# A change to a kernel

A Trainium2 kernel in Tile for eight cores. Each change is traced through the code before it is run; then its result is given, and at the end why.

## The inputs

From the reference program:

~~~python
D_MODEL = 1024
BATCH = 1
SEQ = 512
DEPTH = 2
CHUNK = 64
D_MIX = D_MODEL
D_CONV = D_MIX // 2
D_POOL = D_MIX - D_CONV
CONV_HEADS = 8
CONV_WIDTH = 31
POOL_WINDOWS = (2, 4, 8, 16)
N_POOL_GROUPS = len(POOL_WINDOWS)
POOL_GROUP = D_POOL // N_POOL_GROUPS
D_IN = 2 * D_CONV + D_POOL
PEER_HEADS = 8
N_KEYS = 128
N_EXPERTS = N_KEYS * N_KEYS
D_KEY = 256
D_HALF = D_KEY // 2
PEER_TOPK = 16
PEER_BLOCK = 128
EPS = 1e-6
kernel_name = "hybrid_conv_pool_peer_encoder"
_drawn_inputs = setup_float32
def setup_float32(seed: int = 0) -> dict:
    key = jax.random.key(0)
    ks = jax.random.split(key, 24)
    f32 = jnp.float32
    D = D_MODEL
    def nrm(k, shape, scale):
        return jax.random.normal(k, shape, f32) * scale
    return {
        "x": nrm(ks[0], (BATCH, SEQ, D), 1.0),
        "c": nrm(ks[1], (BATCH, D), 1.0),
        "w_ada": nrm(ks[2], (DEPTH, D, 6 * D), 0.5 * D ** -0.5),
        "b_ada": nrm(ks[3], (DEPTH, 6 * D), 0.02),
        "norm1_g": 1.0 + nrm(ks[4], (DEPTH, D), 0.05),
        "norm2_g": 1.0 + nrm(ks[5], (DEPTH, D), 0.05),
        "w_in": nrm(ks[6], (DEPTH, D, D_IN), D ** -0.5),
        "w_out": nrm(ks[7], (DEPTH, D_MIX, D), D_MIX ** -0.5),
        "conv_w": nrm(ks[8], (DEPTH, CONV_WIDTH, D_CONV), CONV_WIDTH ** -0.5),
        "conv_b": nrm(ks[9], (DEPTH, D_CONV), 0.02),
        "conv_ln_g": 1.0 + nrm(ks[10], (DEPTH, D_CONV), 0.05),
        "conv_ln_b": nrm(ks[11], (DEPTH, D_CONV), 0.02),
        "pool_w": nrm(ks[12], (DEPTH, N_POOL_GROUPS, POOL_GROUP, POOL_GROUP), POOL_GROUP ** -0.5),
        "pool_b": nrm(ks[13], (DEPTH, N_POOL_GROUPS, POOL_GROUP), 0.02),
        "pool_scale": 1.0 + nrm(ks[14], (DEPTH, D_POOL), 0.1),
        "peer_wq": nrm(ks[15], (DEPTH, D, PEER_HEADS * D_KEY), D ** -0.5),
        "peer_keys": nrm(ks[16], (DEPTH, PEER_HEADS, 2, N_KEYS, D_HALF), D_HALF ** -0.5),
        "peer_u": nrm(ks[17], (DEPTH, N_EXPERTS, D), D ** -0.5),
        "peer_v": nrm(ks[18], (DEPTH, N_EXPERTS, D), (PEER_HEADS * PEER_TOPK) ** -0.5),
        "final_g": 1.0 + nrm(ks[19], (D,), 0.05),
    }
def setup_float32(seed=0):
    import zlib
    import numpy as np
    out = dict(_drawn_inputs(seed))
    spreads = {}
    factors = {'norm1_g': 3.355,
     'norm2_g': 8.0,
     'conv_b': 8.0,
     'conv_ln_g': 5.498,
     'conv_ln_b': 8.0,
     'pool_b': 8.0,
     'peer_wq': 2.858,
     'peer_keys': 2.828,
     'peer_u': 3.158,
     'peer_v': 2.842}
    for name, (base, spread) in spreads.items():
        noise = np.random.default_rng([zlib.crc32(name.encode()), seed]).standard_normal(out[name].shape)
        drawn = base * np.exp(spread * noise) if base else spread * noise
        out[name] = __import__('jax').numpy.asarray(drawn.astype(out[name].dtype))
    for name, factor in factors.items():
        out[name] = (out[name] * factor).astype(out[name].dtype)
    return out
def setup_inputs():
    return {k: jnp.asarray(v).astype(jnp.bfloat16) for k, v in setup_float32(0).items()}
~~~

## The kernel

This version passes the check below. Parts that the changes do not touch are left out, as marked.

~~~python
from contextlib import contextmanager
import numpy as np
import concourse.bass as bass
from concourse import mybir
from concourse.kernels.custom_comms.mesh import tile_mesh_allgather_device, tile_mesh_alltoall_device
AF = mybir.ActivationFunctionType
ALU = mybir.AluOpType
AX = mybir.AxisListType
F32 = mybir.dt.float32
BF = mybir.dt.bfloat16
F16 = mybir.dt.float16
U32 = mybir.dt.uint32
I32 = mybir.dt.int32
GROUPS = [list(range(8))]
EPS = 1e-6
LAG = 2
CORES = ("core_a", "core_b", "hbm")
def input_shard_spec():
    return {
        "w_ada": (None, None, CORES),
        "b_ada": (None, CORES),
        "conv_w": (None, None, CORES),
        "conv_b": (None, CORES),
        "pool_w": (None, ("core_a", "core_b"), None, "hbm"),
        "pool_b": (None, ("core_a", "core_b"), "hbm"),
        "pool_scale": (None, CORES),
        "peer_u": (None, CORES, None),
        "peer_v": (None, CORES, None),
    }
def _core_table():
    t = np.zeros((8, 128, 24), np.float32)
    for r in range(8):
        g = r // 2
        w = 2 << g
        t[r, :, 0:4] = [1.0, float(g >= 1), float(g >= 2), float(g >= 3)]
        t[r, :, 4] = 1.0 / w
        t[r, :, 8:24] = 1.0 / np.minimum(np.arange(16) + 1.0, float(w))
    return t.reshape(8 * 128, 24)
def kernel(tc, ins, outs):
    nc = tc.nc
    P = nc.gpsimd
    out = outs[0]
    with tc.sbuf_pool(name="sb", bufs=1) as sb, tc.psum_pool(name="ps", bufs=1) as ps:
        def st(shape, dt, name, tag=None, bufs=None):
            kw = {}
            if tag is not None:
                kw["tag"] = tag
            if bufs is not None:
                kw["bufs"] = bufs
            return sb.tile(shape, dt, name=name, **kw)
        def pt(shape, dt, name, tag, bufs):
            return ps.tile(shape, dt, name=name, tag=tag, bufs=bufs)
        def gather(o, i, pat="R p f -> S p R f"):
            tile_mesh_allgather_device(tc, o, i, pat, replica_groups=GROUPS)
        def a2a(o, i):
            tile_mesh_alltoall_device(tc, o, i, replica_groups=GROUPS)
        def after(a, b):
            info = mybir.DependencyInfo(mybir.DependencyClass.NoSync, mybir.DependencyReason.DATA)
            tc.add_manual_dep(a.ins, b.ins.name, info, reason="order")
        class Ordered:
            def __init__(self):
                self.prev = None
            def _next(self, i):
                if self.prev is not None:
                    after(i, self.prev)
                self.prev = i
                return i
            def matmul(self, *a, **k):
                return self._next(nc.tensor.matmul(*a, **k))
            def transpose(self, *a, **k):
                return self._next(nc.tensor.transpose(*a, **k))
        T = Ordered()
        class Gated:
            def __init__(self, eng):
                self.eng = eng
                self.behind = []
            def __getattr__(self, name):
                f = getattr(self.eng, name)
                def call(*a, **k):
                    i = f(*a, **k)
                    for b in self.behind:
                        after(i, b)
                    return i
                return call
        V, S = Gated(nc.vector), Gated(nc.scalar)
        @contextmanager
        def gate(v, s=None):
            V.behind.append(v)
            if s is not None:
                S.behind.append(s)
            yield
            V.behind.pop()
            if s is not None:
                S.behind.pop()
        def hold(ap, n=1):
            w = nc.sync.dma_start(out=seen[0:1, 128 - n:128], in_=ap.bitcast(BF))
            after(w, loads_i[-1])
            loads_i.append(w)
        loads = []
        seen = st([1, 128], BF, "seen")
        def load(dst, src):
            i = nc.sync.dma_start(out=dst, in_=src)
            if loads_i:
                after(i, loads_i[-1])
            if len(loads) >= LAG:
                info = mybir.DependencyInfo(mybir.DependencyClass.Sync, mybir.DependencyReason.DATA)
                tc.add_manual_dep(i.ins, loads[-LAG].ins.name, info, reason="pace")
            loads_i.append(i)
            loads.append(i)
        loads_i = []
        table = nc.inline_tensor(_core_table())
        pid = nc.sync.partition_id()
        rowa = st([64, 128], BF, "rowa")
        rows = st([128, 128], BF, "rows")
        R_C, R_B, R_N1 = 0, 8, 32
        R_N2, R_FG, R_LG, R_LB, R_CB, R_PB, R_PS = 0, 16, 32, 48, 64, 66, 68
        V.memset(rowa[:], 0.0)
        V.memset(rows[:], 0.0)
        xin = st([64, 1024], BF, "xin", tag="oh", bufs=3)
        nc.sync.dma_start(out=rowa[R_C:R_C + 8, :], in_=ins["c"].rearrange("o (b p) -> (o b) p", p=128))
        nc.sync.dma_start(out=rowa[R_B:R_B + 12, :], in_=ins["b_ada"].rearrange("l (b p) -> (l b) p", p=128))
        nc.scalar.dma_start(out=rowa[R_N1:R_N1 + 16, :], in_=ins["norm1_g"].rearrange("l (b p) -> (l b) p", p=128))
        wada = {}
        def load_wada(l):
            wada[l] = []
            n = 2 if l == 0 else 4
            for h in range(n):
                k = 8 // n
                w = st([128, k, 768], BF, f"wada{l}{h}", tag="aw" if l == 0 else "u", bufs=3)
                load(w[:], ins["w_ada"][l, 128 * k * h:128 * k * (h + 1), :].rearrange("(k p) n -> p k n", p=128))
                wada[l] += [w[:, i] for i in range(k)]
        load_wada(0)
        for c in range(2):
            nc.sync.dma_start(out=xin[32 * c:32 * c + 32, :], in_=ins["x"][0, bass.ds(pid * 32 + 256 * c, 32), :])
        cws = {}
        for l in range(2):
            cws[l] = st([32, 128], BF, f"cw{l}")
            V.memset(cws[l][:], 0.0)
        for h in range(2):
            nc.scalar.dma_start(out=cws[0][0:31, 64 * h:64 * h + 64], in_=ins["conv_w"][0])
        coret = st([128, 24], F32, "coret")
        def load_small():
            nc.sync.dma_start(out=coret[:], in_=table[bass.ds(pid * 128, 128), :])
            for h in range(2):
                nc.sync.dma_start(out=rows[R_LG:R_LG + 16, 64 * h:64 * h + 64], in_=ins["conv_ln_g"].rearrange("l (b p) -> (l b) p", p=64))
                nc.sync.dma_start(out=rows[R_LB:R_LB + 16, 64 * h:64 * h + 64], in_=ins["conv_ln_b"].rearrange("l (b p) -> (l b) p", p=64))
            nc.sync.dma_start(out=rows[R_CB:R_CB + 2, 0:64], in_=ins["conv_b"][:, :])
            nc.sync.dma_start(out=rows[R_PB:R_PB + 2, 0:64], in_=ins["pool_b"].rearrange("l g p -> l (g p)"))
            nc.sync.dma_start(out=rows[R_PS:R_PS + 2, 0:64], in_=ins["pool_scale"][:, :])
            nc.sync.dma_start(out=rows[R_N2:R_N2 + 16, :], in_=ins["norm2_g"].rearrange("l (b p) -> (l b) p", p=128))
            nc.sync.dma_start(out=rows[R_FG:R_FG + 8, :], in_=ins["final_g"].rearrange("(b p) -> b p", p=128))
            for h in range(2):
                nc.sync.dma_start(out=cws[1][0:31, 64 * h:64 * h + 64], in_=ins["conv_w"][1])
        iotaf = st([128, 128], F32, "iotaf", tag="m", bufs=10)
        P.iota(iotaf[:], pattern=[[1, 128]], base=0, channel_multiplier=-1, allow_small_or_imprecise_dtypes=True)
        idb = st([128, 128], BF, "idb")
        V.tensor_scalar(out=idb[:], in0=iotaf[:], scalar1=0.0, scalar2=None, op0=ALU.is_equal)
        idh = st([128, 128], F16, "idh")
        V.tensor_scalar(out=idh[:], in0=iotaf[:], scalar1=0.0, scalar2=None, op0=ALU.is_equal)
        id2 = st([128, 64], BF, "id2")
        V.tensor_tensor(out=id2[:], in0=idb[:, 0:64], in1=idb[:, 64:128], op=ALU.add)
        ones = st([128, 128], F32, "ones")
        V.memset(ones[:], 1.0 / 1024)
        epsr = st([1, 128], F32, "epsr")
        V.memset(epsr[:], EPS)
        one1 = st([1, 64], F32, "one1")
        V.memset(one1[:], 1.0)
        ones5 = st([128, 128], F32, "ones5")
        V.memset(ones5[:], 0.0)
        for h in range(2):
            V.memset(ones5[64 * h:64 * h + 64, 64 * h:64 * h + 64], 1.0 / 512)
        iotae = st([128, 128, 16], F16, "iotae")
        iotak = st([128, 16, 16], F16, "iotak")
        P.iota(iotak[:], pattern=[[1, 16], [0, 16]], base=0, channel_multiplier=0, allow_small_or_imprecise_dtypes=True)
        vps = pt([128, 512], BF, "vps", "pG", 1)
        T.transpose(vps[:, 0:64], rowa[:], idb[0:64, 0:64])
        veca = st([128, 64], F32, "veca")
        V.tensor_copy(out=veca[:], in_=vps[:, 0:64])
        xps = pt([128, 1024], BF, "xps", "pT", 1)
        for b in range(8):
            T.transpose(xps[:, 64 * b:64 * b + 64], xin[:, 128 * b:128 * b + 128], idb[0:64, 0:64])
        xv = xps[:, 0:512].rearrange("p (b t) -> p b t", t=64)
        xs = {}
        for c in range(2):
            xs[0, c] = st([128, 8, 32], F32, f"xT{c}", tag="x", bufs=4)
            V.tensor_copy(out=xs[0, c][:], in_=xv[:, :, 32 * c:32 * c + 32])
        vec = st([128, 128], F32, "vec")
        def late_vecs():
            vp2 = pt([128, 512], BF, "vp2", "pG", 1)
            T.transpose(vp2[:, 0:128], rows[:], idb[:])
            V.tensor_copy(out=vec[:], in_=vp2[:, 0:128])
        cth = st([128, 8], F32, "cth")
        S.activation(cth[:], veca[:, R_C:R_C + 8], AF.Tanh, scale=0.5)
        cond = st([128, 8], F32, "cond")
        V.scalar_tensor_tensor(out=cond[:], in0=cth[:], scalar=1.0, in1=veca[:, R_C:R_C + 8], op0=ALU.add, op1=ALU.mult)
        condb = st([128, 8, 2], F16, "condb")
        V.tensor_copy(out=condb[:, :, 0], in_=cond[:])
        V.tensor_tensor(out=condb[:, :, 1], in0=cond[:], in1=condb[:, :, 0], op=ALU.subtract)
        mods = {}
        last = {}
        made = {}
        def make_mod(l):
            mp = pt([128, 512], F32, f"mp{l}", "pM", 1)
            for k in range(8):
                for cb in range(6):
                    last[f"mod{l}"] = T.matmul(mp[:, 2 * cb:2 * cb + 2], lhsT=wada[l][k][:, 128 * cb:128 * cb + 128], rhs=condb[:, k, :], start=(k == 0 and cb == 0), stop=(k == 7 and cb == 5))
                if k == 5:
                    yield
            mpc = st([128, 12], F32, f"mpc{l}")
            V.tensor_copy(out=mpc[:], in_=mp[:, 0:12])
            m6 = st([128, 6], F32, f"m6{l}")
            mv = mpc[:].rearrange("p (a b) -> p a b", b=2)
            V.tensor_tensor(out=m6[:], in0=mv[:, :, 0], in1=mv[:, :, 1], op=ALU.add)
            V.scalar_tensor_tensor(out=m6[:], in0=m6[:], scalar=0.5, in1=veca[:, R_B + 6 * l:R_B + 6 * l + 6], op0=ALU.mult, op1=ALU.add)
            mg = st([128, 8, 6], F32, f"mg{l}")
            made[l] = m6
            yield
            gather(mg[:], m6[:])
            mods[l] = m = st([128, 48], F32, f"mod{l}")
            src = mg[:].rearrange("p a b -> p (a b)")
            V.scalar_tensor_tensor(out=m[:, 8:16], in0=src[:, 8:16], scalar=1.0, in1=veca[:, R_N1 + 8 * l:R_N1 + 8 * l + 8], op0=ALU.add, op1=ALU.mult)
            V.tensor_copy(out=m[:, 0:8], in_=src[:, 0:8])
            yield src
        def finish_mod(l, src):
            m = mods[l]
            V.tensor_copy(out=m[:, 24:32], in_=src[:, 24:32])
            V.tensor_copy(out=m[:, 40:48], in_=src[:, 40:48])
            V.scalar_tensor_tensor(out=m[:, 32:40], in0=src[:, 32:40], scalar=1.0, in1=vec[:, R_N2 + 8 * l:R_N2 + 8 * l + 8], op0=ALU.add, op1=ALU.mult)
            V.tensor_scalar(out=m[:, 16:24], in0=src[:, 16:24], scalar1=0.5, scalar2=None, op0=ALU.mult)
        taps = {}
        def mix_taps(l):
            cps = pt([128, 1024], BF, f"cps{l}", "pT", 1)
            T.transpose(cps[:, 0:32], cws[l][:], idb[0:32, 0:32])
            cwt = st([128, 32], BF, f"cwt{l}", tag="cwt", bufs=2)
            V.tensor_scalar(out=cwt[:], in0=cps[:, 0:32], scalar1=0.5, scalar2=None, op0=ALU.mult)
            cwts[l] = cwt
        cwts = {}
        def mix_band(l):
            cwt = cwts[l]
            dg = st([128, 32, 64], BF, f"dg{l}", tag="dg", bufs=1)
            P.tensor_tensor(out=dg[:], in0=id2[:].unsqueeze(1).broadcast_to([128, 32, 64]), in1=cwt[:].unsqueeze(2).broadcast_to([128, 32, 64]), op=ALU.mult)
            taps[l] = dg
        def load_mix(l):
            w = {}
            w["wi"] = st([128, 8, 256], BF, f"wi{l}", tag="wi", bufs=1)
            src = ins["w_in"][l]
            load(w["wi"][:, :, 0:64], src[:, bass.ds(pid * 64, 64)].rearrange("(k p) n -> p k n", p=128))
            load(w["wi"][:, :, 64:128], src[:, bass.ds(pid * 64 + 512, 64)].rearrange("(k p) n -> p k n", p=128))
            load(w["wi"][:, :, 128:256], src[:, bass.ds((pid // 2) * 128 + 1024, 128)].rearrange("(k p) n -> p k n", p=128))
            w["pw"] = st([128, 64], BF, f"pw{l}", tag="pw", bufs=2)
            nc.sync.dma_start(out=w["pw"][:], in_=ins["pool_w"][l, 0])
            w["dg"] = taps[l]
            return w
        def load_wo(l, qs=(0, 1)):
            ts = []
            for q in qs:
                w = st([128, 4, 1024], BF, f"wo{l}{q}", tag="aw", bufs=3)
                for h in range(2):
                    load(w[64 * h:64 * h + 64], ins["w_out"][l, 512 * h + 256 * q:512 * h + 256 * q + 256, :].rearrange("(r p) n -> p r n", p=64))
                ts.append(w)
            return ts
        def load_wq(l, j):
            w = st([128, 8, 512], BF, f"wq{l}{j}", tag="wv", bufs=4)
            for h in range(2):
                load(w[:, 4 * h:4 * h + 4], ins["peer_wq"][l, 512 * h:512 * h + 512, 512 * j:512 * j + 512].rearrange("(k p) n -> p k n", p=128))
            return w
        def load_v(l, j):
            w = st([128, 16, 256], BF, f"v{l}{j}", tag="wv", bufs=4)
            for h in range(2):
                load(w[:, 8 * h:8 * h + 8], ins["peer_v"][l, 1024 * h:1024 * h + 1024, 256 * j:256 * j + 256].rearrange("(e p) d -> p e d", p=128))
            return w
        uts = {0: [], 1: []}
        us = {0: [], 1: []}
        def load_u(l, j):
            w = st([128, 2, 1024], BF, f"u{l}{j}", tag="u", bufs=3)
            us[l].append(w)
            load(w[:], ins["peer_u"][l, 256 * j:256 * j + 256, :].rearrange("(q p) d -> p q d", p=128))
        def flip_u(l, n):
            for k in range(n):
                e = len(uts[l])
                w = us[l][e // 2]
                tp = pt([128, 1024], BF, f"tp{l}{e}", "pT" if e % 2 == 0 else "pG", 1)
                for b in range(8):
                    T.transpose(tp[:, 128 * b:128 * b + 128], w[:, e % 2, 128 * b:128 * b + 128], idb[:])
                uT = st([128, 8, 128], BF, f"uT{l}{e}", tag="uT", bufs=16)
                eng = V.tensor_copy if l == 1 and e in (2, 5) else S.copy
                eng(out=uT[:].rearrange("p a b -> p (a b)"), in_=tp[:])
                uts[l].append(uT)
        nwarm = 0
        def warm(n):
            nonlocal nwarm
            nwarm += 1
            d = pt([128, 512], F32, f"warm{nwarm}", "pX", 2)
            for k in range(n):
                T.matmul(d[:], lhsT=idh[:], rhs=iotae[:, 0:32, :], start=True, stop=True)
        def load_keys(l):
            kn = st([128, 16, 128], BF, f"kn{l}", tag="s8", bufs=1)
            load(kn[:], ins["peer_keys"][l].rearrange("h p k d -> k (h p) d"))
            return kn
        def flip_keys(l, kn):
            kt = st([128, 16, 128], BF, f"kt{l}", tag="kt", bufs=1)
            for h in range(2):
                kp = pt([128, 1024], BF, f"kp{l}{h}", "pT" if h == 0 else "pG", 1)
                for j in range(8):
                    T.transpose(kp[:, 128 * j:128 * j + 128], kn[:, 8 * h + j, :], idb[:])
                S.copy(out=kt[:, 8 * h:8 * h + 8, :].rearrange("p a b -> p (a b)"), in_=kp[:])
            kts[l] = kt
        def rsqrt(v, name):
            n, w = v.shape[0], v.shape[1]
            def f(nm, dt=F32):
                return st([n, w], dt, f"{nm}{name}", tag=nm, bufs=1)
            ih, y, vh, t1 = f("rs_i", I32), f("rs_y"), f("rs_h"), f("rs_t")
            V.tensor_scalar(out=ih[:], in0=v.bitcast(I32), scalar1=1, scalar2=None, op0=ALU.logical_shift_right)
            V.tensor_scalar(out=y[:].bitcast(I32), in0=ih[:], scalar1=-1.0, scalar2=float(0x5F376908), op0=ALU.mult, op1=ALU.add)
            V.tensor_scalar(out=vh[:], in0=v, scalar1=-0.5, scalar2=None, op0=ALU.mult)
            for k in (1.50087896, 1.50000057):
                V.tensor_tensor(out=t1[:], in0=y[:], in1=y[:], op=ALU.mult)
                V.tensor_tensor(out=t1[:], in0=t1[:], in1=vh[:], op=ALU.mult)
                V.scalar_tensor_tensor(out=y[:], in0=t1[:], scalar=k, in1=y[:], op0=ALU.add, op1=ALU.mult)
            return y
        def bw(ap, w):
            return ap.unsqueeze(2).broadcast_to([ap.shape[0], ap.shape[1], w])
        def mean_sq(x, name, tag="pM"):
            rp = pt([128, 512], F32, f"rp{name}", tag, 1)
            T.matmul(rp[:, 0:32], lhsT=epsr[:], rhs=one1[:, 0:32], start=True, stop=False)
            sq = st([128, 8, 32], F32, f"sq{name}", tag="m", bufs=10)
            S.activation(sq[:], x, AF.Square)
            rd = st([128, 32], F32, f"rd{name}", tag="rd", bufs=2)
            last["rd"] = V.tensor_reduce(out=rd[:], in_=sq[:].rearrange("p b t -> p t b"), axis=AX.X, op=ALU.add)
            last[name + "r"] = T.matmul(rp[:, 0:32], lhsT=ones[:], rhs=rd[:], start=False, stop=True)
            return rp[:, 0:32]
        def norm_mod(x, a, b, name, rp, send):
            xa = st([128, 8, 32], F32, f"xa{name}", tag="m", bufs=10)
            after(V.tensor_tensor(out=xa[:], in0=x, in1=bw(a, 32), op=ALU.mult), last["rd"])
            r = rsqrt(rp, name)
            t = st([128, 8, 32], F32, f"t{name}", tag="m", bufs=10)
            V.tensor_tensor(out=t[:], in0=xa[:], in1=r[:].unsqueeze(1).broadcast_to([128, 8, 32]), op=ALU.mult)
            pair = st([128, 8, 2, 32], F16, f"pair{name}", tag="pair", bufs=2)
            if send is not None:
                hi = st([128, 8, 32], F16, f"hi{name}", tag="hi", bufs=2)
                V.tensor_tensor(out=hi[:], in0=t[:], in1=bw(b, 32), op=ALU.add)
                send(hi)
                S.copy(out=pair[:, :, 0, :], in_=hi[:])
                V.tensor_tensor(out=t[:], in0=t[:], in1=bw(b, 32), op=ALU.add)
                last["pair"] = V.tensor_tensor(out=pair[:, :, 1, :], in0=t[:], in1=hi[:], op=ALU.subtract)
            else:
                V.tensor_tensor(out=t[:], in0=t[:], in1=bw(b, 32), op=ALU.add)
                V.tensor_copy(out=pair[:, :, 0, :], in_=t[:])
                last["pair"] = V.tensor_tensor(out=pair[:, :, 1, :], in0=t[:], in1=pair[:, :, 0, :], op=ALU.subtract)
            return pair
        hgs, yrs, pairs, sps, gts, kts = {}, {}, {}, {}, {}, {}
        def head(l, c, rp=None):
            m = mods[l]
            if rp is None:
                rp = mean_sq(xs[l, c][:], f"a{l}{c}")
            pair = norm_mod(xs[l, c][:], m[:, 8:16], m[:, 0:8], f"a{l}{c}", rp, None)
            hgs[l, c] = hg = st([128, 8, 512], F16, f"hg{l}{c}", tag="r8", bufs=2)
            gather(hg[:], pair[:].rearrange("p a i t -> p (a i t)"))
        def heads(l, rps):
            m = mods[l]
            ps2 = [norm_mod(xs[l, 0][:], m[:, 8:16], m[:, 0:8], f"a{l}0", rps[0], None)]
            with gate(last["pair"]):
                ps2.append(norm_mod(xs[l, 1][:], m[:, 8:16], m[:, 0:8], f"a{l}1", rps[1], None))
            for c in range(2):
                hgs[l, c] = st([128, 8, 512], F16, f"hg{l}{c}", tag="r8", bufs=2)
            with tc.collective(replica_groups=GROUPS, shared_outs=[hgs[l, 0][:], hgs[l, 1][:]], sems=2) as cc:
                for c in range(2):
                    inc = cc.remote_dma_broadcast_einops(hgs[l, c][:], ps2[c][:].rearrange("p a i t -> p (a i t)"), remote_sem=cc.sems[c], repeat="R p f -> S p R f")
                    cc.wait_inc(cc.sems[c], inc, acquire=[hgs[l, c][:]])
        def zproj(l, c, w, tag):
            hg = hgs[l, c]
            zs = []
            for nm, c0 in (("zc", 0), ("zq", 128)):
                z = pt([128, 512], F32, f"{nm}{l}{c}", tag, 2)
                for i in range(2):
                    for b in range(8):
                        j = T.matmul(z[:, 0:256], lhsT=w["wi"][:, b, c0:c0 + 128], rhs=hg[:, :, 64 * b + 32 * i:64 * b + 32 * i + 32], start=(i == 0 and b == 0), stop=(i == 1 and b == 7))
                zs.append(z[:, 0:256])
            last["z"] = j
            return zs
        hist = {}
        def mix_a(l, c, w, zs, first=False):
# ... lines 383 to 386 left out
            if c == 0:
                V.memset(zp[:, 0:16], 0.0)
                V.memset(up[:, 0:30], 0.0)
            else:
                hz, hu = hist[l]
                V.tensor_copy(out=zp[:, 0:16], in_=hz[:, 256:272])
# ... lines 393 to 397 left out
            u = st([64, 256], F32, f"uu{l}{c}", tag="m", bufs=10)
            V.scalar_tensor_tensor(out=u[:], in0=th[:], scalar=1.0, in1=zc[0:64], op0=ALU.add, op1=ALU.mult)
            V.tensor_copy(out=up[0:64, 30:286], in_=u[:])
            gl = last["gl"] = V.tensor_tensor(out=up[64:128, 30:286], in0=u[:], in1=up[0:64, 30:286], op=ALU.subtract)
            def conv():
                hist["cv", l, c] = cv = pt([128, 512], F32, f"cv{l}{c}", *(("pS", 1) if first else ("pX", 2)))
                for k in range(0, 32, 2):
                    last["cv"] = T.matmul(cv[:, 0:257], lhsT=w["dg"][:, k:k + 2, :], rhs=up[:, k:k + 257], start=(k == 0), stop=(k == 30))
# ... lines 406 to 458 left out
            def half_mean(src, nm):
                rd = st([128, 16], F32, f"{nm}r{l}{c}", tag="rd2", bufs=2)
                last[nm + "r"] = V.tensor_reduce(out=rd[:], in_=src.rearrange("p r t -> p t r"), axis=AX.X, op=ALU.add)
                o = pt([128, 512], F32, f"{nm}{l}{c}", "pM", 1)
                if nm == "va":
                    T.matmul(o[:, 0:16], lhsT=epsr[:], rhs=one1[:, 0:16], start=True, stop=False)
                last["stat"] = T.matmul(o[:, 0:16], lhsT=ones5[:], rhs=rd[:], start=(nm != "va"), stop=True)
                return o[:, 0:16]
            def bt(ap):
                return ap.unsqueeze(1).broadcast_to([128, 8, 16])
# ... lines 469 to 501 left out
        def norm2(l, c):
            m = mods[l]
            rp = mean_sq(xm[l, c][:], f"b{l}{c}")
            h2[l, c] = hg = st([128, 8, 256], F16, f"h2g{l}{c}", tag="r4", bufs=3)
            pairs[l, c] = norm_mod(xm[l, c][:], m[:, 32:40], m[:, 24:32], f"b{l}{c}", rp, lambda hi: gather(hg[:], hi[:].rearrange("p a t -> p (a t)")))
        def query(l, c, wq):
            pair = pairs[l, c]
            qs = []
            for g in range(2):
                if g == 1:
                    yield
                qp = pt([128, 512], F32, f"qp{l}{c}{g}", "pA" if (l, c) == (1, 0) else "pX", 2)
                for j in range(8):
                    k = 8 * g + j
                    for b in range(8):
                        T.matmul(qp[:, 64 * j:64 * j + 64], lhsT=wq[k // 4][:, b, 128 * (k % 4):128 * (k % 4) + 128], rhs=pair[:, b], start=(b == 0), stop=(b == 7))
                qf = st([128, 8, 32], F32, f"qf{l}{c}{g}", tag="m", bufs=10)
                V.tensor_reduce(out=qf[:], in_=qp[:].rearrange("p (j i t) -> p j t i", i=2, t=32), axis=AX.X, op=ALU.add)
                qh = st([128, 8, 32], F16, f"qh{l}{c}{g}", tag="q", bufs=4)
                S.copy(out=qh[:], in_=qf[:])
                ql = st([128, 8, 32], F16, f"ql{l}{c}{g}", tag="q", bufs=4)
                last["ql"] = V.tensor_tensor(out=ql[:], in0=qf[:], in1=qh[:], op=ALU.subtract)
                qs.append((qh, ql))
            yield
            kt = kts[l]
            sp = pt([128, 4, 128], F32, f"sp{l}{c}", "pS", 1)
            for h in range(8):
                hq, hh = h % 4, h // 4
                for p in range(2):
                    hp = 2 * h + p
                    for i in range(2):
                        last["sp"] = T.matmul(sp[32 * hq:32 * hq + 32, 2 * hh + p, :], lhsT=qs[hp // 8][i][:, hp % 8, :], rhs=kt[:, hp, :], start=(i == 0), stop=(i == 1), tile_position=(0, 32 * hq))
            sps[l, c] = sp
            yield
        pqhs = {}
        def select(l, c):
            sp = sps[l, c]
            tv = st([128, 4, 16], F32, f"tv{l}{c}", tag="tv", bufs=2)
            ti = st([128, 4, 16], U32, f"ti{l}{c}", tag="ti", bufs=2)
            for r in range(4):
                if r == 2:
                    yield
                s2 = st([128, 128], F32, f"s2{l}{c}{r}", tag="s2", bufs=2)
                V.max(out=tv[:, r, 0:8], in_=sp[:, r, :])
                V.max_index(out=ti[:, r, 0:8], in_max=tv[:, r, 0:8], in_values=sp[:, r, :])
                V.match_replace(out=s2[:], in_to_replace=tv[:, r, 0:8], in_values=sp[:, r, :], imm_value=-3.0e38)
                V.max(out=tv[:, r, 8:16], in_=s2[:])
                V.max_index(out=ti[:, r, 8:16], in_max=tv[:, r, 8:16], in_values=s2[:])
            tif = st([128, 4, 16], F16, f"tif{l}{c}", tag="tif", bufs=2)
            V.tensor_copy(out=tif[:], in_=ti[:])
            yield
            comb = []
            for h2 in range(2):
                cb = st([128, 16, 16], F32, f"cb{l}{c}{h2}", tag="m", bufs=10)
                V.tensor_tensor(out=cb[:], in0=tv[:, 2 * h2, :].unsqueeze(2).broadcast_to([128, 16, 16]), in1=tv[:, 2 * h2 + 1, :].unsqueeze(1).broadcast_to([128, 16, 16]), op=ALU.add)
                comb.append(cb)
            bv = st([128, 2, 16], F32, f"bv{l}{c}", tag="bv", bufs=2)
            bj = st([128, 2, 16], U32, f"bj{l}{c}", tag="bj", bufs=2)
            for h2 in range(2):
                cf = comb[h2][:].rearrange("q a b -> q (a b)")
                c2 = st([128, 256], F32, f"c2{l}{c}{h2}", tag="c2", bufs=1)
                V.max(out=bv[:, h2, 0:8], in_=cf)
                V.max_index(out=bj[:, h2, 0:8], in_max=bv[:, h2, 0:8], in_values=cf)
                V.match_replace(out=c2[:], in_to_replace=bv[:, h2, 0:8], in_values=cf, imm_value=-3.0e38)
                V.max(out=bv[:, h2, 8:16], in_=c2[:])
                V.max_index(out=bj[:, h2, 8:16], in_max=bv[:, h2, 8:16], in_values=c2[:])
            sm = st([128, 2, 16], F32, f"sm{l}{c}", tag="sm", bufs=2)
            V.tensor_tensor(out=sm[:], in0=bv[:], in1=bv[:, :, 0:1].broadcast_to([128, 2, 16]), op=ALU.subtract)
            S.activation(sm[:], sm[:], AF.Exp)
            yield
            ab = st([128, 2, 2, 16], U32, f"ab{l}{c}", tag="ab", bufs=2)
            V.tensor_scalar(out=ab[:, 0], in0=bj[:], scalar1=4, scalar2=None, op0=ALU.logical_shift_right)
            V.tensor_scalar(out=ab[:, 1], in0=bj[:], scalar1=15, scalar2=None, op0=ALU.bitwise_and)
            abf = st([128, 2, 2, 16], F16, f"abf{l}{c}", tag="abf", bufs=2)
            V.tensor_copy(out=abf[:], in_=ab[:])
            pk = st([128, 3, 2, 16], F32, f"pk{l}{c}", tag="pk", bufs=2)
            for p in range(2):
                e1 = st([128, 2, 16, 16], F16, f"e1{l}{c}{p}", tag="e1", bufs=1)
                V.tensor_tensor(out=e1[:], in0=abf[:, p].unsqueeze(2).broadcast_to([128, 2, 16, 16]), in1=iotak[:].unsqueeze(1).broadcast_to([128, 2, 16, 16]), op=ALU.is_equal)
                V.tensor_tensor(out=e1[:], in0=e1[:], in1=tif[:].rearrange("q (h p) k -> q h p k", p=2)[:, :, p, :].unsqueeze(3).broadcast_to([128, 2, 16, 16]), op=ALU.mult)
                V.tensor_reduce(out=pk[:, p], in_=e1[:].rearrange("q h a k -> q h k a"), axis=AX.X, op=ALU.add)
            ss = st([128, 2], F32, f"ss{l}{c}", tag="ss", bufs=2)
            V.tensor_reduce(out=ss[:], in_=sm[:], axis=AX.X, op=ALU.add)
            V.reciprocal(out=ss[:], in_=ss[:])
            V.tensor_tensor(out=pk[:, 2], in0=sm[:], in1=ss[:].unsqueeze(2).broadcast_to([128, 2, 16]), op=ALU.mult)
            pq = st([128, 3, 32], F32, f"pq{l}{c}", tag="pq", bufs=2)
            V.transpose(pq[:].rearrange("q a b -> q (a b)"), pk[:].rearrange("q a b c -> q (a b c)"))
            pqh = st([128, 3, 32], F16, f"pqh{l}{c}", tag="pqh", bufs=2)
            V.tensor_copy(out=pqh[:], in_=pq[:])
            pqhs[l, c] = pqh
            yield
        def build(l, c, pqh, behind=None):
# ... lines 594 to 596 left out
            for h in range(2):
                def pb(j):
                    return pqh[:, j, 16 * h:16 * h + 16].unsqueeze(1).broadcast_to([128, 128, 16])
                oh1 = st([128, 128, 16], F16, f"oh1{l}{c}{h}", tag="oh", bufs=3)
                i = V.tensor_tensor(out=oh1[:], in0=iotae[:], in1=pb(0), op=ALU.is_equal)
                if behind is not None and h == 0:
                    after(i, behind)
                last[f"oh{h}"] = V.tensor_tensor(out=oh1[:], in0=oh1[:], in1=pb(2), op=ALU.mult)
                oh2 = st([128, 128, 16], F16, f"oh2{l}{c}{h}", tag="oh", bufs=3)
                V.tensor_tensor(out=oh2[:], in0=iotae[:], in1=pb(1), op=ALU.is_equal)
                for q in range(4):
                    if q % 2 == 0:
                        yield
                    gp = pt([128, 4, 128], F32, f"gp{l}{c}{h}{q}", "pG" if q % 2 == 0 else "pT", 1)
                    for t in range(4):
                        T.matmul(gp[:, t, :], lhsT=oh2[:, :, 4 * q + t], rhs=oh1[:, :, 4 * q + t], start=True, stop=True)
# ... lines 613 to 619 left out
        aps = {}
        def a_half(l, c, e):
            if (l, c) not in aw:
                aw[l, c] = st([128, 16, 256], F16, f"aw{l}{c}", tag="aw", bufs=3)
            if e % 2 == 0:
                aps[l, c] = pt([128, 512], F32, f"ap{l}{c}{e // 2}", "pA", 2)
            ap, i = aps[l, c], e % 2
            for b in range(8):
                T.matmul(ap[:, 256 * i:256 * i + 256], lhsT=uts[l][e][:, b, :], rhs=h2[l, c][:, :, 32 * b:32 * b + 32], start=(b == 0), stop=(b == 7))
            if i == 1:
                S.activation(aw[l, c][:, e - 1:e + 1].rearrange("p e f -> p (e f)"), ap[:], AF.Gelu)
        def a_tiles(l, c, ps_):
            for k in ps_:
                a_half(l, c, 2 * k)
                a_half(l, c, 2 * k + 1)
        def weigh(l, c, ks=range(4)):
            g = gts[l, c]
            for k in ks:
                v = aw[l, c][:, 4 * k:4 * k + 4].rearrange("p e (r t) -> p e r t", t=32)
                i = V.tensor_tensor(out=v, in0=v, in1=g[:, :, 4 * k:4 * k + 4, :].rearrange("p r e t -> p e r t"), op=ALU.mult)
            last["weigh"] = i
        ysd, yrv = {}, {}
        def values(l, c, vt, js, beside=()):
            if (l, c) not in ysd:
                ysd[l, c] = st([128, 2, 8, 128] if c == 1 else [128, 8, 2, 128], F16, f"ysd{l}{c}", tag="ysd", bufs=1)
            for j in js:
                yp = pt([128, 512], F32, f"yp{l}{c}{j}", "pA", 2)
                for i in range(2):
                    for e in range(16):
                        T.matmul(yp[:, 256 * i:256 * i + 256], lhsT=vt[j][:, e, 128 * i:128 * i + 128], rhs=aw[l, c][:, e], start=(e == 0), stop=(e == 15))
                    if beside:
                        w = beside.pop(0)
                        for f in w:
                            f() if callable(f) else next(f)
                yd = ysd[l, c][:, j // 2] if c == 1 else ysd[l, c][:, :, j // 2]
                S.copy(out=yd[:, :, 64 * (j % 2):64 * (j % 2) + 64].rearrange("p r (b t) -> p b r t", t=32), in_=yp[:].rearrange("p (b r t) -> p b r t", r=8, t=32))
                if (l, c) not in yrv:
                    yrv[l, c] = st([128, 2, 8, 128] if c == 1 else [128, 8, 2, 128], F16, f"yrv{l}{c}", tag="r4", bufs=3)
                if c == 1 and j % 2 == 1:
                    a2a(yrv[l, c][:, j // 2], ysd[l, c][:, j // 2])
                if c == 0 and j == 3:
                    swap0(l)
        def swap0(l):
            a2a(yrv[l, 0][:].rearrange("p r h f -> p r (h f)"), ysd[l, 0][:].rearrange("p r h f -> p r (h f)"))
        def settle(l, c, h=None):
            m = mods[l]
            if not h:
                xs[l + 1, c] = st([128, 8, 32], F32, f"x2{l}{c}", tag="x", bufs=4)
            yt = pt([128, 512], F32, f"yt{l}{c}{h}", "pM" if h else "pS", 1)
            b0, nb = (0, 8) if h is None else (4 * h, 4)
            for r in range(8):
                y = yrv[l, c][:, r] if h is None else yrv[l, c][:, h, r, :]
                T.matmul(yt[:, 0:32 * nb], lhsT=idh[:], rhs=y, start=(r == 0), stop=(r == 7))
            xc = xs[l + 1, c][:, b0:b0 + nb, :]
            V.tensor_tensor(out=xc, in0=yt[:, 0:32 * nb].rearrange("p (a b) -> p a b", b=32), in1=bw(m[:, 40 + b0:40 + b0 + nb], 32), op=ALU.mult)
            V.tensor_tensor(out=xc, in0=xc, in1=xm[l, c][:, b0:b0 + nb, :], op=ALU.add)
        def emit(c):
            x = xs[2, c][:]
            rp = mean_sq(x, f"f{c}")
            xa = st([128, 8, 32], F32, f"xf{c}", tag="m", bufs=10)
            V.tensor_tensor(out=xa[:], in0=x, in1=bw(vec[:, R_FG:R_FG + 8], 32), op=ALU.mult)
            r = rsqrt(rp, f"f{c}")
            ob = st([128, 8, 32], BF, f"ob{c}", tag="hi", bufs=2)
            V.tensor_tensor(out=ob[:], in0=xa[:], in1=r[:].unsqueeze(1).broadcast_to([128, 8, 32]), op=ALU.mult)
            yield
            op = pt([128, 1024], BF, f"op{c}", "pT", 1)
            for b in range(8):
                g, j = b // 2, b % 2
                T.transpose(op[32 * g:32 * g + 32, 128 * j:128 * j + 128], ob[:, b, :], idb[:], tile_position=(0, 32 * g))
            ot = st([128, 256], BF, f"ot{c}", tag="hi", bufs=2)
            V.tensor_copy(out=ot[:], in_=op[:, 0:256])
            og = st([128, 8, 256], BF, f"og{c}", tag="r4", bufs=3)
            gather(og[:], ot[:])
            for g in range(4):
                dst = out[0].rearrange("(c r t) n -> c t r n", c=2, t=32)[c, :, :, 256 * g:256 * g + 256]
                (nc.sync if g % 2 == 0 else nc.scalar).dma_start(out=dst, in_=og[32 * g:32 * g + 32])
            yield
        m0 = make_mod(0)
        next(m0)
        next(m0)
        mg0 = next(m0)
        rp = [mean_sq(xs[0, c][:], f"a0{c}") for c in range(2)]
        mix_taps(0)
        mix_band(0)
        mw = load_mix(0)
        load_small()
        P.iota(iotae[:], pattern=[[1, 128], [0, 16]], base=0, channel_multiplier=0, allow_small_or_imprecise_dtypes=True)
        load_u(0, 0)
        with tc.high_priority():
            heads(0, rp)
        hold(hgs[0, 1][0:1, 0, 0:1])
        load_u(0, 1)
        wo = load_wo(0, (0,))
        flip_u(0, 2)
        warm(3)
        with gate(last["pair"]):
            late_vecs()
            finish_mod(0, mg0)
            mix_taps(1)
        warm(2)
        zs = {}
        zs[0] = zproj(0, 0, mw, "pA")
        with tc.high_priority():
            a0 = mix_a(0, 0, mw, zs[0])
            next(a0)
            next(a0)
            next(a0)
        flip_u(0, 2)
        with tc.high_priority():
            next(a0)
        wo += load_wo(0, (1,))
        wq = [load_wq(0, j) for j in range(4)]
        kn = load_keys(0)
        load_u(0, 2)
        zs[1] = zproj(0, 1, mw, "pA")
        a1 = mix_a(0, 1, mw, zs[1], first=True)
        b0, b1 = (mix_b(0, c, wo) for c in range(2))
        with gate(last["ysv"]):
            next(a1)
        with tc.high_priority():
            next(b0)
            next(b0)
        next(a1)
        for j in range(3, 8):
            load_u(0, j)
        warm(4)
        with tc.high_priority():
            next(b0)
            norm2(0, 0)
        warm(9)
        q = query(0, 0, wq)
        with gate(last["pair"]):
            next(a1)
            next(q)
            next(q)
            next(a1)
        a_tiles(0, 0, range(1))
        flip_keys(0, kn)
        a_tiles(0, 0, range(1, 2))
        next(q)
        flip_u(0, 2)
        with gate(last["pair"]):
            next(b1)
        a_tiles(0, 0, range(2, 3))
        next(b1)
        flip_u(0, 2)
        s0 = select(0, 0)
        for k in range(4):
            next(s0)
        flip_u(0, 2)
        a_tiles(0, 0, range(3, 4))
        flip_u(0, 2)
        with tc.high_priority():
            next(b1)
        a_tiles(0, 0, range(4, 5))
        flip_u(0, 2)
        a_tiles(0, 0, range(5, 6))
        with tc.high_priority():
            norm2(0, 1)
        with gate(last["pair"]):
            g0 = build(0, 0, pqhs[0, 0])
            next(g0)
        flip_u(0, 2)
        mix_band(1)
        load_wada(1)
        a_tiles(0, 0, range(6, 7))
        m1 = make_mod(1)
        next(m1)
        a_tiles(0, 0, range(7, 8))
        q = query(0, 1, wq)
        next(q)
        next(q)
        next(g0)
        vt = [load_v(0, j) for j in range(4)]
        for j in range(3):
            load_u(1, j)
        next(q)
        next(g0)
        a_tiles(0, 1, range(0, 1))
        next(g0)
        a_tiles(0, 1, range(1, 2))
        next(g0)
        next(m1)
        with tc.high_priority():
            weigh(0, 0)
        mg1 = next(m1)
# ... lines 806 to 808 left out
        next(s1)
        with gate(last["weigh"]):
            next(s1)
        p1 = pqhs[0, 1]
        a_tiles(0, 1, range(2, 6))
        finish_mod(1, mg1)
        mw = load_mix(1)
        g1 = build(0, 1, p1, last["weigh"])
        next(g1)
        values(0, 0, vt, range(4), [[], [], [], [g1], [g1], [g1], [g1]])
        a_tiles(0, 1, range(6, 7))
        weigh(0, 1, range(3))
        a_tiles(0, 1, range(7, 8))
        weigh(0, 1, range(3, 4))
        wo = load_wo(1, (0,))
        wq = []
        def own(f, *a):
            def g():
                with tc.high_priority():
                    f(*a)
            return g
        def flips(n):
            return lambda: flip_u(1, n)
        def settle0():
            settle(0, 0)
        def head0():
            head(1, 0, rps[0])
            hold(hgs[1, 0][0:1, 0, 0:1])
            wo.extend(load_wo(1, (1,)))
            kt1.append(load_keys(1))
            load_u(1, 3)
            load_u(1, 4)
            wq.append(load_wq(1, 0))
        kt1 = []
        b0 = mix_b(1, 0, wo)
        rps = {}
        def z10():
            zs[0] = zproj(1, 0, mw, "pX")
            mx[0] = mix_a(1, 0, mw, zs[0])
            next(mx[0])
        def stat(c):
            rps[c] = mean_sq(xs[1, c][:], f"a1{c}", "pM" if c == 0 else "pS")
        mx = {}
        values(0, 1, vt, range(4), [
            [own(settle0), flips(1)],
            [own(stat, 0), own(head0), flips(1)],
            [flips(1)],
            [flips(1), lambda: wq.append(load_wq(1, 1)), lambda: load_u(1, 5), own(z10)],
            [own(lambda: (next(mx[0]), next(mx[0]))), flips(2), own(lambda: next(mx[0]))],
            [flips(1), lambda: wq.append(load_wq(1, 2)), lambda: load_u(1, 6), own(next, b0), flips(1), own(next, b0)],
            [],
            [lambda: wq.append(load_wq(1, 3)), lambda: load_u(1, 7), own(settle, 0, 1, 0)],
        ])
        with tc.high_priority():
            next(b0)
        flip_keys(1, kt1[0])
        with tc.high_priority():
            settle(0, 1, 1)
            stat(1)
            head(1, 1, rps[1])
            norm2(1, 0)
        flip_u(1, 2)
        warm(5)
        zs[1] = zproj(1, 1, mw, "pX")
        a1 = mix_a(1, 1, mw, zs[1])
        with tc.high_priority():
            next(a1)
            next(a1)
        q = query(1, 0, wq)
        with gate(last["ph"]):
            next(q)
            next(q)
        with tc.high_priority():
            next(a1)
            next(a1)
        a_half(1, 0, 0)
        next(q)
        a_half(1, 0, 1)
        s0 = select(1, 0)
        b1 = mix_b(1, 1, wo)
        with tc.high_priority():
            next(b1)
        with gate(last["mur"]):
            next(s0)
        flip_u(1, 1)
        a_half(1, 0, 2)
        with tc.high_priority():
            next(b1)
        with gate(last["yy"]):
            next(s0)
        a_half(1, 0, 3)
        flip_u(1, 2)
        a_tiles(1, 0, range(2, 3))
        with tc.high_priority():
            next(b1)
        a_tiles(1, 0, range(3, 4))
        x11 = last["x1"]
        with tc.high_priority():
            norm2(1, 1)
        flip_u(1, 2)
        a_tiles(1, 0, range(4, 5))
        flip_u(1, 1)
        with gate(x11):
            next(s0)
        q = query(1, 1, wq)
        next(q)
        next(q)
        a_tiles(1, 0, range(5, 6))
        next(q)
        a_tiles(1, 0, range(6, 8))
        with tc.high_priority():
            with gate(last["ql"]):
                next(s0)
                g0 = build(1, 0, pqhs[1, 0])
                next(g0)
        a_tiles(1, 1, range(0, 2))
        next(g0)
        a_tiles(1, 1, range(2, 3))
        next(g0)
        a_tiles(1, 1, range(3, 4))
        next(g0)
        next(g0)
        a_tiles(1, 1, range(4, 5))
        vt = [load_v(1, j) for j in range(4)]
        with tc.high_priority():
            weigh(1, 0)
        s1 = select(1, 1)
        with gate(last["oh1"]):
            for k in range(3):
                next(s1)
        with gate(last["weigh"]):
            next(s1)
        p1 = pqhs[1, 1]
        a_tiles(1, 1, range(5, 7))
        g1 = build(1, 1, p1)
        next(g1)
        values(1, 0, vt, range(4), [[], [], [], [], [g1], [g1, g1], [g1], []])
        weigh(1, 1, range(3))
        a_tiles(1, 1, range(7, 8))
        weigh(1, 1, range(3, 4))
        e0 = emit(0)
# ... lines 950 to 955 left out
~~~

## The check

Each version is built for the chip and then run in the instruction-level simulator with its race detector on. The run must end, and the outputs must be finite and agree with the reference within bounds. A version can fail by a data race, a semaphore race, a deadlock, NaN or inf, wrong values, a read of memory that it has not written, or a refusal by the build. The simulator fills memory that was never written with NaN and refuses most reads of bytes that still belong to an earlier tile. Tile gives a tile its slot at its first write; tiles of one tag take their slots in the order in which the code first writes them, while other ready work may be reordered; a deadlock over slots is found when the kernel is built. The race detector takes semaphore waits and drains, with what follows from them, as order. Queue order serves between TensorE's matmuls and transposes, except in the row-tile case below; on another engine it does not order a compute instruction's write after an earlier compute instruction's read, whatever the distance. It also counts as data races, when nothing orders them, two engines on one PSUM bank and 32-partition quadrant, reads included; two matmuls from different row tiles of one tiling mode into one bank and quadrant; and two Pool instructions in which different Q7 cores both read or both write the same 16 partitions, the cores being counted from each operand's start partition. A wait on an engine's compute instruction covers its earlier compute instructions. Most reads of SBUF or PSUM bytes last written under another tensor's name are refused, padding included.

## Change 1, to the kernel above

~~~diff
--- before.py
+++ after.py
@@ -129,9 +129,10 @@
                 w = st([128, k, 768], BF, f"wada{l}{h}", tag="aw" if l == 0 else "u", bufs=3)
                 load(w[:], ins["w_ada"][l, 128 * k * h:128 * k * (h + 1), :].rearrange("(k p) n -> p k n", p=128))
                 wada[l] += [w[:, i] for i in range(k)]
+                if l == 0 and h == 0:
+                    for c in range(2):
+                        nc.sync.dma_start(out=xin[32 * c:32 * c + 32, :], in_=ins["x"][0, bass.ds(pid * 32 + 256 * c, 32), :])
         load_wada(0)
-        for c in range(2):
-            nc.sync.dma_start(out=xin[32 * c:32 * c + 32, :], in_=ins["x"][0, bass.ds(pid * 32 + 256 * c, 32), :])
         cws = {}
         for l in range(2):
             cws[l] = st([32, 128], BF, f"cw{l}")
@@ -176,12 +177,14 @@
         T.transpose(vps[:, 0:64], rowa[:], idb[0:64, 0:64])
         veca = st([128, 64], F32, "veca")
         V.tensor_copy(out=veca[:], in_=vps[:, 0:64])
-        xps = pt([128, 1024], BF, "xps", "pT", 1)
-        for b in range(8):
-            T.transpose(xps[:, 64 * b:64 * b + 64], xin[:, 128 * b:128 * b + 128], idb[0:64, 0:64])
-        xv = xps[:, 0:512].rearrange("p (b t) -> p b t", t=64)
         xs = {}
-        for c in range(2):
+        xps = []
+        def flip_x():
+            xps.append(pt([128, 1024], BF, "xps", "pT", 1))
+            for b in range(8):
+                T.transpose(xps[0][:, 64 * b:64 * b + 64], xin[:, 128 * b:128 * b + 128], idb[0:64, 0:64])
+        def xcopy(c):
+            xv = xps[0][:, 0:512].rearrange("p (b t) -> p b t", t=64)
             xs[0, c] = st([128, 8, 32], F32, f"xT{c}", tag="x", bufs=4)
             V.tensor_copy(out=xs[0, c][:], in_=xv[:, :, 32 * c:32 * c + 32])
         vec = st([128, 128], F32, "vec")
@@ -204,14 +207,14 @@
             for k in range(8):
                 for cb in range(6):
                     last[f"mod{l}"] = T.matmul(mp[:, 2 * cb:2 * cb + 2], lhsT=wada[l][k][:, 128 * cb:128 * cb + 128], rhs=condb[:, k, :], start=(k == 0 and cb == 0), stop=(k == 7 and cb == 5))
-                if k == 5:
+                if k == (3 if l == 0 else 5):
                     yield
             mpc = st([128, 12], F32, f"mpc{l}")
             V.tensor_copy(out=mpc[:], in_=mp[:, 0:12])
             m6 = st([128, 6], F32, f"m6{l}")
             mv = mpc[:].rearrange("p (a b) -> p a b", b=2)
             V.tensor_tensor(out=m6[:], in0=mv[:, :, 0], in1=mv[:, :, 1], op=ALU.add)
-            V.scalar_tensor_tensor(out=m6[:], in0=m6[:], scalar=0.5, in1=veca[:, R_B + 6 * l:R_B + 6 * l + 6], op0=ALU.mult, op1=ALU.add)
+            last["m6"] = V.scalar_tensor_tensor(out=m6[:], in0=m6[:], scalar=0.5, in1=veca[:, R_B + 6 * l:R_B + 6 * l + 6], op0=ALU.mult, op1=ALU.add)
             mg = st([128, 8, 6], F32, f"mg{l}")
             made[l] = m6
             yield
@@ -696,27 +699,30 @@
             yield
         m0 = make_mod(0)
         next(m0)
-        next(m0)
+        flip_x()
+        xcopy(0)
+        rp = [mean_sq(xs[0, 0][:], "a00")]
+        with tc.high_priority():
+            next(m0)
         mg0 = next(m0)
-        rp = [mean_sq(xs[0, c][:], f"a0{c}") for c in range(2)]
-        mix_taps(0)
+        with gate(last["m6"]):
+            xcopy(1)
+            rp.append(mean_sq(xs[0, 1][:], "a01", "pS"))
+            mix_taps(0)
         mix_band(0)
         mw = load_mix(0)
         load_small()
         P.iota(iotae[:], pattern=[[1, 128], [0, 16]], base=0, channel_multiplier=0, allow_small_or_imprecise_dtypes=True)
-        load_u(0, 0)
         with tc.high_priority():
             heads(0, rp)
         hold(hgs[0, 1][0:1, 0, 0:1])
-        load_u(0, 1)
         wo = load_wo(0, (0,))
-        flip_u(0, 2)
-        warm(3)
+        load_u(0, 0)
+        warm(8)
         with gate(last["pair"]):
             late_vecs()
             finish_mod(0, mg0)
             mix_taps(1)
-        warm(2)
         zs = {}
         zs[0] = zproj(0, 0, mw, "pA")
         with tc.high_priority():
@@ -728,6 +734,7 @@
         with tc.high_priority():
             next(a0)
         wo += load_wo(0, (1,))
+        load_u(0, 1)
         wq = [load_wq(0, j) for j in range(4)]
         kn = load_keys(0)
         load_u(0, 2)
@@ -746,7 +753,8 @@
         with tc.high_priority():
             next(b0)
             norm2(0, 0)
-        warm(9)
+        flip_u(0, 2)
+        warm(5)
         q = query(0, 0, wq)
         with gate(last["pair"]):
             next(a1)
@@ -758,13 +766,18 @@
         a_tiles(0, 0, range(1, 2))
         next(q)
         flip_u(0, 2)
-        with gate(last["pair"]):
+        with tc.high_priority():
             next(b1)
-        a_tiles(0, 0, range(2, 3))
-        next(b1)
+        mur = last["mur"]
+        a_half(0, 0, 4)
+        with tc.high_priority():
+            next(b1)
+        a_half(0, 0, 5)
         flip_u(0, 2)
         s0 = select(0, 0)
-        for k in range(4):
+        with gate(mur):
+            next(s0)
+        for k in range(3):
             next(s0)
         flip_u(0, 2)
         a_tiles(0, 0, range(3, 4))
@@ -867,8 +880,8 @@
             stat(1)
             head(1, 1, rps[1])
             norm2(1, 0)
-        flip_u(1, 2)
-        warm(5)
+        flip_u(1, 4)
+        warm(2)
         zs[1] = zproj(1, 1, mw, "pX")
         a1 = mix_a(1, 1, mw, zs[1])
         with tc.high_priority():
@@ -890,14 +903,13 @@
             next(b1)
         with gate(last["mur"]):
             next(s0)
-        flip_u(1, 1)
         a_half(1, 0, 2)
         with tc.high_priority():
             next(b1)
         with gate(last["yy"]):
             next(s0)
         a_half(1, 0, 3)
-        flip_u(1, 2)
+        flip_u(1, 1)
         a_tiles(1, 0, range(2, 3))
         with tc.high_priority():
             next(b1)
~~~

### Trace

1. The hunks in order.
- H1: the two `xin` DMAs move between the loads of `wada00` and `wada01` (sync queue).
- H2: the transposes into `xps` (tag pT, 1 slot) and the copies into `xs[0, c]` (tag x) become `flip_x` and `xcopy`.
- H3: the first yield of `make_mod(0)` moves to k == 3; `last["m6"]` is recorded.
- H4: `flip_x`, `xcopy(0)` and `mean_sq(..., "a00")` (default tag pM) sit inside `make_mod(0)`; `a01` goes to pS; `load_u(0, 1)` and the first `flip_u(0, 2)` leave; `load_wo` comes before `load_u(0, 0)`; `warm(8)`.
- H5: `load_u(0, 1)` comes after the first remaining `flip_u(0, 2)`.
- H6: `flip_u(0, 2)` and `warm(5)` after `norm2(0, 0)`.
- H7: `a_tiles(0, 0, range(2, 3))` is split into `a_half` 4 and 5; `s0` is gated on `mur`.
- H8, H9: the layer 1 flips are redistributed.

2. H1. `xin` is allocated before `load_wada` is defined, so the name exists. Both halves `xin[0:32]` and `xin[32:64]` are written once, as `l == 0 and h == 0` holds on one trip. The transposes in `flip_x` read `xin` after those writes are traced, so the dependency is recorded.

3. H2. `xps[0]` is written on columns 0 to 511 by eight transposes of 64 columns, and `xcopy` reads `0:512` only. The single pT slot passes from `xps` to `cps0` in `mix_taps(0)`. The last reader of `xps` is `xcopy(1)`, gated on `m6`, and it is traced before `mix_taps(0)`. On its own this handover is sound, provided `m6` can be produced.

4. H3 and H4, the tag pM. `mp = pt([128, 512], F32, f"mp{l}", "pM", 1)` and `rp = pt([128, 512], F32, f"rp{name}", tag, 1)` with `tag="pM"` as the default. The call `mean_sq(xs[0, 0][:], "a00")` passes no tag, so `mp0` and `rpa00` share one slot. The TensorE order is fixed by `T = Ordered()`: each matmul or transpose gets `after(i, self.prev)`. The traced sequence is:
- first `next(m0)`: k = 0..3, 24 matmuls into `mp0`; the first (k = 0, cb = 0) is the first write and takes the pM slot;
- `flip_x()`: 8 transposes into `xps`;
- `mean_sq`: `T.matmul(rp[:, 0:32], lhsT=epsr[:], ..., start=True, stop=False)`, the first write of `rpa00`, then the `ones` matmul;
- second `next(m0)`: k = 4..7, 24 more matmuls into `mp0`, then `V.tensor_copy(out=mpc[:], in_=mp[:, 0:12])`.

5. Can `rpa00` get its slot at that point? The slot is held by `mp0`, whose release depends on all its accessors, the matmuls k = 4..7 and the `mpc` copy among them. The matmul k = 4, cb = 0 carries the edge `after(i, self.prev)`, where `prev` is the `ones` matmul of `a00`, which in turn follows the `epsr` matmul. The cycle reads: `epsr` matmul into `rpa00` needs the pM slot; the slot needs the release of `mp0`; the release needs matmul (k = 7, cb = 5) and the `mpc` copy; those need matmul (k = 4, cb = 0); that one needs the `epsr` matmul by the ordering edge. `tc.high_priority()` around the second `next(m0)` changes the priority among ready instructions and removes no edge. With `bufs` 1 there is no second slot.

6. Does the passing code have a line that avoids this? There the three `next(m0)` calls run back to back, so all 48 matmuls and the `mpc` copy are traced before any `mean_sq`. One point needs resolving: the passing code puts both `rpa00` and `rpa01` in pM while `rpa00` is read only later, in `heads`. Its readers are the VectorE instructions of `rsqrt`, which carry no edge behind the TensorE chain, so the scheduler can run them early and free the slot. In the new order the remaining users of `mp0` are TensorE matmuls chained behind the blocked one, so reordering gives no way out. For layer 1, `make_mod(1)` yields at k == 5; between its `next` calls the printed code runs `a_tiles`, `query` and `build`, on tags pA, pX, pS, pG and pT, with no printed pM write. The diff moves only `a01` to pS, which leaves `a00` on pM. The cycle holds on every schedule and is a deadlock over slots, found at build.

7. H4, the rest. `rpa01` on pS: later pS users (`cv` with `first=True`, `sp00`) come after `heads` reads it. `warm(8)` reads `iotae[:, 0:32, :]`, written by the `P.iota` traced before it. `gate(last["m6"])` finds its key, since the second `next(m0)` sets it.

8. H4 to H7, layer 0 flips. The calls are: after `a0` (e = 0, 1, reading `us[0][0]`, loaded earlier), H6 (e = 2, 3, `us[0][1]`), after `next(q)` (4, 5), after `a_half` 5 (6, 7), then four more pairs (8 to 15). That is 8 calls of 2, so 16, as before. `a_tiles` 0 and 1 need e = 0..3, `a_half` 4 and 5 need e = 4, 5; each is flipped beforehand.

9. Tag u, 3 slots. `u00`, `u01`, `u02` take them. `u03` waits on `u00`, freed by flips 0 and 1. `u04` waits on `u01`, now freed only by the H6 flips, after `norm2(0, 0)`. The loads of `wo`, `u01`, `wq` and `kn` are all earlier in the `load` chain than `u04`, so no printed line makes the H6 flips wait on it. `mix_a` and `mix_b` are partly left out, and their use of slots here is not judged.

10. H7. `a_half(0, 0, 4)` allocates `ap002` on pA and `a_half(0, 0, 5)` finishes it with the Gelu; the two `start=(b == 0)` groups in one bank run one after the other, as in `a_tiles`. Between them is the second `next(b1)`, and `last["mur"]` is set in `half_mean`, whose call sites are in left-out lines.

11. H8 and H9, layer 1 flips. Inside `values(0, 1)`: 1+1+1+1+2+1+1 = 8. Old remainder 2+1+2+2+1 = 8; new remainder 4+0+1+2+1 = 8; total 16. After H8, e = 8..11 read `us[1][4]` and `us[1][5]`, both loaded inside `values`. Before `a_tiles(1, 0, range(2, 3))` 13 tiles exist, and all 16 exist before `range(5, 6)`. The uT slot of e = 11 was freed by layer 0's `a_tiles(0, 1, ...)`, traced earlier.

12. Weighing. Steps 4 to 6 give a cycle made wholly of printed lines: the single pM slot held by `mp0`, the first write of `rpa00` placed in the middle of its accumulation, and the `Ordered` edges on TensorE. It is certain on every schedule and lies at the very start of the program, ahead of anything possible in steps 9 and 10. The forecast is that the build reports a deadlock over the pM slot, and the simulator never runs.

Verdict before the run: it deadlocks (chance of passing: 3 in 100).

### Result

The version deadlocked.

~~~text
concourse.bass_interp.DeadlockException: Deadlock detected!
Tile rpa00_194 (needed by I-195, InstMatmult from kernel.py::69) is waiting for a slot of tag 'pM' of pool 'ps' (bufs=1); all of that tag's slots are held by mp0_158.
If the tiles on a line above must be live at the same time, raise bufs= for their tag or give some of them another tag.
Core 0, ins I-200, InstMatmult from kernel.py::69 deadlocked waiting for instruction I-195, InstMatmult from kernel.py::69 to start in instruction I-200
Core 0, ins I-201, InstMatmult from kernel.py::69 deadlocked waiting for instruction I-200, InstMatmult from kernel.py::69 to start in instruction I-201
~~~

## Trying a fix

Steps 4 to 6 found this: `rpa00_194`, needed by I-195, waits for tag 'pM', whose one slot `mp0_158` holds, and I-200 waits on I-195. A repair must give `rpa00` another bank. pS is free then; `rpa01` can take pM after `mpc`.

~~~diff
--- before.py
+++ after.py
@@ -702,5 +702,5 @@
         flip_x()
         xcopy(0)
-        rp = [mean_sq(xs[0, 0][:], "a00")]
+        rp = [mean_sq(xs[0, 0][:], "a00", "pS")]
         with tc.high_priority():
             next(m0)
@@ -708,5 +708,5 @@
         with gate(last["m6"]):
             xcopy(1)
-            rp.append(mean_sq(xs[0, 1][:], "a01", "pS"))
+            rp.append(mean_sq(xs[0, 1][:], "a01"))
             mix_taps(0)
         mix_band(0)
~~~

`rpa00` opens pS while `mp0` keeps pM; `rpa01` follows the last `mp0` matmul and the `mpc` copy, neither of which needs it. No tag or slot is added, so the PSUM total stays. Both sums are read in `heads`, before the next printed pS user. The remaining risk is a second fault in the moved layer 0 flips or the split `next(b1)`, whose body is left out; layer 1 already uses that interleaving. Chance of passing: 85 in 100.

The patched version passed the check.

The patched version passed, so giving `a00` the pS slot and letting `a01` take pM breaks the cycle, and no second fault shows; it was not run on a chip. The patch cures the fault and keeps the interleaved `mean_sq`. It gives up only the pM and pS placement of the two sums. The "must" in the plan was too strong: tracing `mean_sq` after the `mpc` copy would also remove the cycle, as the kernel before the change shows, but that would take back the interleaving. No run tested the flip and load hunks alone, so none is proven separately.

## Why change 1 failed

Two tiles that must be live at once cannot share a tag with `bufs=1`; the message states this rule. What makes them live at once is in the code: the `Ordered` edge puts the remaining `mp0` matmuls behind the sum's. Before the change, all of `make_mod(0)` was traced ahead of any `mean_sq`, so `mp0` could be released first.

On a chip. The build stops while the instructions are being ordered, so no program exists and nothing reaches a chip.

The trace in hindsight. Step 5 decided it, and the build reported the same tiles and tag. Step 6 holds too: reordering gave no way out. Steps 9 and 10 stood next to left-out lines of `mix_a` and `mix_b` and left them unjudged. The patched version keeps those loads, flips and gates unchanged, which settles that they pass the check together with the rest. The trace named no second fault.

To carry over. When a change interleaves new matmuls into the middle of an open PSUM accumulation, check the pool tag of every new PSUM tile, default arguments included, against the open tile's tag and `bufs`. The rule is wider than accumulation: there is a cycle whenever every slot of a tag is held by a tile whose release waits on an instruction ordered behind the first write of the tile that needs the slot. A shared tag alone is no fault where the earlier tile can be released first.
